# A change to a kernel

A Trainium2 kernel in raw Bass. Each change is traced through the code before it is run; then its result is given, and at the end why.

## The inputs

From the reference program:

~~~python
D_MODEL = 1024
BATCH = 1
SEQ = 512
DEPTH = 2
N_A_LAYERS = DEPTH // 2
N_B_LAYERS = DEPTH - N_A_LAYERS
CONV_WIDTH = 3
D_FF = 2816
N_HEADS = 8
QK_NOPE_DIM = 128
QK_ROPE_DIM = 64
V_HEAD_DIM = 128
Q_LORA_RANK = 512
KV_LORA_RANK = 256
ROPE_THETA = 10000.0
RMS_EPS = 1e-6
Q_BLOCK = 128
DEPTH_2 = 1
HEAD_DIM = 64
A_GROUPS = 4
A_WIDTH = A_GROUPS * HEAD_DIM
CHUNK = 128
B_HEADS = 6
B_WIDTH = B_HEADS * HEAD_DIM
DIL_PAIRS = ((128, 1), (512, 4), (2048, 16))
C_HEADS_PER_GROUP = 2
C_GROUPS = len(DIL_PAIRS)
C_HEADS = C_GROUPS * C_HEADS_PER_GROUP
C_WIDTH = C_HEADS * HEAD_DIM
C_DILATIONS = tuple(d for (w, d) in DIL_PAIRS for _ in range(C_HEADS_PER_GROUP))
N_OFFSETS = DIL_PAIRS[0][0] // DIL_PAIRS[0][1] + 1
MIX_WIDTH = A_WIDTH + B_WIDTH + C_WIDTH
IN_WIDTH = 2 * A_WIDTH + 3 * B_WIDTH + 3 * C_WIDTH
EPS = 1e-6
N_MOD = 6
_drawn_inputs = setup_inputs
def setup_inputs(seed=0):
    out = dict(first_inputs(seed))
    for name, value in second_inputs(seed + 1).items():
        if name != "x":
            out[name + "_2"] = value
    return out
def setup_inputs(seed=0):
    import zlib
    import numpy as np
    out = dict(_drawn_inputs(seed))
    spreads = {}
    factors = {'b_mix_norm': 8.0,
     'b_q_norm': 8.0,
     'kv_in_norm': 8.0,
     'kv_norm': 8.0,
     'ffn_norm': 2.939,
     'g_sgu_2': 5.374,
     'conv_b_2': 4.281,
     'b_sp_2': 2.811}
    for name, (base, spread) in spreads.items():
        noise = np.random.default_rng([zlib.crc32(name.encode()), seed]).standard_normal(out[name].shape)
        drawn = base * np.exp(spread * noise) if base else spread * noise
        out[name] = __import__('jax').numpy.asarray(drawn.astype(out[name].dtype))
    for name, factor in factors.items():
        out[name] = (out[name] * factor).astype(out[name].dtype)
    return out
~~~

## The kernel

This version passes the check below. Parts that the changes do not touch are left out, as marked.

~~~python
from contextlib import ExitStack
import numpy as np
import concourse.bass as bass
from concourse import mybir
F32 = mybir.dt.float32
F32R = mybir.dt.float32r
I32 = mybir.dt.int32
BF16 = mybir.dt.bfloat16
ACT = mybir.ActivationFunctionType
ALU = mybir.AluOpType
AX_X = mybir.AxisListType.X
P = 128
D = 1024
KD = D // P
S = 512
D_FF = 2816
FF = D_FF // P
# ... lines 18 to 24 left out
HD = 64
# ... lines 26 to 31 left out
BLK = 8
TILE = BLK * P
RAW = 4
SPL = 2
ADA = 3
CONV = 3
LINE = 4 * S
# ... lines 39 to 82 left out
def build(nc, w_tiles, ada_tiles, c_in, x_in, vec_in, const_in, rope_in, mask_in, gsgu_in, wsp_in, pos_in, out):
    T0, M0, DONE_T, DONE_M = schedule()
    NT = len(DONE_T)
    BY_DVE = halves(T0)
    V = vec_layout()
    C = const_layout()
    ctx = ExitStack()
    with ctx:
        def sb(name, shape, dt=F32, stack=ctx, align=32):
            return stack.enter_context(nc.sbuf_tensor(name, shape, dt, align_bytes=align))
        def sem(name):
            return ctx.enter_context(nc.semaphore(name))
# ... lines 95 to 98 left out
        gm = sb("gm", [P, 4, KD])
# ... lines 100 to 102 left out
        X = sb("X", [P, KD, S], align=LINE)
# ... lines 104 to 106 left out
        WH = [sb(f"WH{i}", [P, TILE], F32R, align=LINE) for i in range(SPL)]
        WL = [sb(f"WL{i}", [P, TILE], F32R, align=LINE) for i in range(SPL)]
# ... lines 109 to 113 left out
        SQ = sb("SQ", [P, 2, S])
# ... lines 115 to 123 left out
        HH = sb("HH", [P, FF, S], F32R, st, align=LINE)
        HL = sb("HL", [P, FF, S], F32R, st, align=LINE)
# ... lines 126 to 157 left out
        CB = sb("CB", [P, 4, S], F32, st)
# ... lines 159 to 168 left out
        VU = sb("VU", [P, 4, S], F32, st2)
# ... lines 170 to 184 left out
        MB = (AT[:, 0, :], SQ[:, 0, :], AT[:, 1, :], SQ[:, 1, :])
        PB = [SQ[:, 0, :], SQ[:, 1, :], RA[:, :], RB[:, :]]
        SB = (4, 5, 2, 3)
        PS = ctx.enter_context(nc.psum_tensor("ps", [P, 8 * S], F32))
        ps = [PS[:, i * S:(i + 1) * S] for i in range(8)]
# ... lines 190 to 196 left out
        s_pe = sem("s_pe")
        s_ev = sem("s_ev")
# ... lines 199 to 202 left out
        s_sq = sem("s_sq")
# ... lines 204 to 208 left out
        s_ssum = sem("s_ssum")
# ... lines 210 to 224 left out
        s_hl = sem("s_hl")
# ... lines 226 to 254 left out
        s_y2l = sem("s_y2l")
        s_z = sem("s_z")
        s_zb = sem("s_zb")
        s_ln = sem("s_ln")
        s_sp = sem("s_sp")
        s_r = sem("s_r")
        s_wa = sem("s_wa")
        s_w = sem("s_w")
        s_bo = sem("s_bo")
        s_cz = sem("s_cz")
        s_near = sem("s_near")
        s_cm = sem("s_cm")
        s_cp = sem("s_cp")
        s_crs = sem("s_crs")
        s_cn = sem("s_cn")
        s_ct = sem("s_ct")
# ... lines 271 to 276 stand in the diff
            first = V[name][0]
            return vec[:, first + i:first + i + 1] if isinstance(i, int) else vec[:, bass.ds(i + first, 1)]
        def cc(name):
            return cst[:, C[name][0]:C[name][0] + C[name][1]]
        def at(t, i):
            return t[:, i, :] if isinstance(i, int) else t[:, bass.ds(i, 1), :].rearrange("p a b -> p (a b)")
        def f32(ap):
            return ap.bitcast(F32)
        def low_done(t):
            mine = t in BY_DVE
            return (s_lov if mine else s_lo), sum((u in BY_DVE) == mine for u in range(t + 1))
        NORM_CHUNKS = [KD, KD, KD, KKV, KQ, KD, KD, KD, KD]
        N_A, N_F0, N_KV, N_LK, N_LQ, N_F1, N_FIN, N_F2, N_END = range(9)
        SQ0 = [sum(NORM_CHUNKS[:i]) for i in range(10)]
        APART = (N_FIN, N_F2, N_END)
        ACC0 = [sum(NORM_CHUNKS[:i]) - sum(n < i for n in APART) for i in range(10)]
# ... lines 293 to 303 left out
        def pair_half(t, p, half):
            return t[:, 2 * p:2 * p + 2, half * 2 * P:(half + 1) * 2 * P]
# ... lines 306 to 314 left out
        def both(banks, a, b):
            return PS[:, banks[0] * S:(banks[1] + 1) * S].rearrange("p (c s) -> p c s", s=S)[:, :, a:b]
        BANKS_Z, BANK_C, BANK_O = (0, 4), (3, 3, 0, 1), 7
        def class_banks(r):
            return PS[:, BANKS_Z[r % 2] * S:(BANKS_Z[r % 2] + 3) * S]
        def unit(u):
            first = BANKS_Z[u // 2 % 2] * S + u % 2 * (S + 2 * P)
            return PS[:, first:first + S + 2 * P]
        PAIR_END = [4 * c + 3 for c in range(B_HEADS // 2)]
        class Chain:
            def __init__(self, eng, s):
                self.eng, self.s, self.n, self.i, self.per = eng, s, 0, None, 0
            def enter(self, i, per):
                self.i, self.per, self.base = i, per, self.n
            def leave(self):
                assert self.n - self.base == self.per, (self.n - self.base, self.per)
# ... lines 331 to 334 left out
            def wait(self):
                self.eng.wait_ge(self.s, self.n if self.i is None else self.i * self.per + self.n)
# ... lines 337 to 339 left out
        def repeat(eng, times, body, chain=None, per=0, peel=0):
            def one(i):
                if chain:
                    chain.enter(i, per)
# ... lines 344 to 351 left out
            if chain:
                chain.n += times * per
        @block.sync
        def _(sp):
# ... lines 356 to 360 left out
            def load_ada(n, m):
                if m == 0:
                    sp.wait_ge(s_hl, FF * (n + 1))
# ... lines 364 to 370 left out
            for m in range(4):
                sp.dma_start(X[:, 2 * m:2 * m + 2, :], x_in[:, 2 * m:2 * m + 2, :]).then_inc(s_in[f"x{m}"], 16)
# ... lines 373 to 378 left out
            for t in range(RAW, NT):
# ... lines 380 to 385 left out
                for n in range(2):
                    down = t - T0[f"DN{n}"]
                    if down == 5:
                        load_ada(n, 0)
                    elif down >= 6 and down % 3 == 0 and down <= 3 * KD:
                        load_ada(n, down // 3 - 1)
                if t == T0["DN0"] + 3 * KD + 2:
                    sp.wait_ge(s_ada, ADA * KD)
                    for half in range(2):
                        sp.dma_start(trig[:, half, :], rope_in[half]).then_inc(s_in["rope"], 16)
            for m in range(KD):
                sp.wait_ge(s_fin, m + 1)
                sp.dma_start(out[:, m, :], X[:, m, :]).then_inc(s_out, 16)
            sp.wait_ge(s_out, 16 * KD)
        @block.gpsimd
        def _(pool):
            def lo(t, k):
# ... lines 403 to 405 left out
                nc.gpsimd.tensor_tensor(WL[k % SPL][:, :], raw[:, k, :], f32(WH[k % SPL][:, :]),
# ... lines 407 to 412 left out
            def lo_tiles(first, end):
                start = -(-first // RAW) * RAW
                for t in range(first, min(start, end)):
# ... lines 416 to 419 left out
                rounds = max(0, (end - start) // RAW)
                repeat(pool, rounds, four, peel=rounds)
                for t in range(start + rounds * RAW, end):
                    lo(t, t % RAW)
            lo_tiles(0, T0["IN2"] + SPL)
# ... lines 425 to 428 left out
            lo_tiles(T0["IN2"] + SPL, T0["UP2"] + SPL)
            modulated(E_F2)
            lo_tiles(T0["UP2"] + SPL, NT)
        @block.scalar
        def _(act):
            ch = Chain(act, s_act)
            act.dma_start(vec[:, 0:GAIN], vec_in[:, 0:GAIN]).then_inc(s_in["gain"], 16)
            def hi(t, i=0, per=0):
                slot = t % RAW
                act.wait_ge(s_raw[slot], i * (16 * per // RAW) + 16 * (t // RAW + 1))
                nc.scalar.activation(WH[t % SPL][:, :], raw[:, slot, :], ACT.Copy).then_inc(s_hi, 1)
            def ahead(t, i=0, per=0):
                if not isinstance(i, int) or t + i * per + SPL < NT:
                    act.wait_ge(s_pe, i * per + DONE_T[t])
                    hi(t + SPL, i, per)
            def apart():
                act.wait_ge(s_set, 1)
            def square(n, m, k, src):
                act.wait_ge(s_acc, m + (ACC0[n] - 1))
                nc.scalar.activation(SQ[:, k % 2, :], src, ACT.Square).then_inc(s_sq, 1)
            def token_root(n, dim=D):
                if n in APART:
                    act.wait_ge(s_ms, 1 + APART.index(n))
                else:
                    act.wait_ge(s_ssum, n + 1)
                nc.scalar.activation(nt[:, 2, :], nt[:, 0, :] if n in APART else ps[4][:, 0:4], ACT.Sqrt, bias=epsc[:, 0:1], scale=1.0 / dim)\
                    .then_inc(s_root, 1)
            def root(n, dim, dst):
                act.wait_ge(s_ssum, n + 1)
                nc.scalar.activation(dst[:, :], ps[4][:, :], ACT.Sqrt, bias=epsc[:, 0:1], scale=1.0 / dim)\
                    .then_inc(s_root, 1)
            def residual(phase, tiles_per_m, gname, n, second=False):
                per = 4 * tiles_per_m
                def body(i):
                    for k in range(4):
                        m = i * 4 + k
                        late = n in APART and m == KD - 1
# ... lines 466 to 471 stand in the diff
                            nc.scalar.activation(at(XH, m), at(X, m), ACT.Copy, scale=vcol(gname, m))\
                                .then_inc(s_xh, 1)
                        nc.scalar.activation(SQ[:, k % 2, :], at(X, m), ACT.Square).then_inc(s_sq, 1)
                        if second:
                            act.wait_ge(s_acc2, m + 1)
                            apart()
                            nc.scalar.activation(AT[:, k % 2, :], at(X, m), ACT.Square, scale=vcol("final", m))\
                                .then_inc(s_sq2, 1)
                        if late:
                            ahead(T0[phase] + (k + 1) * tiles_per_m - 1, i, per)
                repeat(act, KD // 4, body, peel=KD // 4 if n in APART else 0)
            def up(f, phase, bias):
                w = f"ffn_conv{f}"
                def newest_tap(M, i, dst, src, j):
                    act.wait_ge(s_ev, i * 4 + (M + 1))
                    apart()
                    nc.scalar.activation(dst[:, :], src[:, 2:S + 2], ACT.Copy, scale=vcol(w, j + 4 * FF))\
                        .then_inc(s_tap, 1)
                def hidden_hi(jj):
                    act.wait_ge(s_h, jj + (FF * f + 1))
                    apart()
                    nc.scalar.activation(at(HH, jj), CU[:, :], ACT.Copy).then_inc(s_hh, 1)
                def body(i):
                    for j in range(2):
                        t, M, jj = T0[phase] + 2 * j, M0[phase] + 2 * j, i * 2 + j
                        if j or not isinstance(i, int):
                            hidden_hi(jj - 1)
                        ahead(t, i, 4)
                        newest_tap(M, i, CG, TG, jj)
                        act.wait_ge(s_gc, jj + (FF * f + 1))
# ... lines 502 to 504 left out
                        ahead(t + 1, i, 4)
                        if j or not isinstance(i, int):
                            act.wait_ge(s_hl, jj + FF * f)
                        newest_tap(M + 1, i, CU, TU, jj + FF)
# ... lines 509 to 512 left out
                repeat(act, FF // 2, body, peel=1)
                hidden_hi(FF - 1)
            hi(0)
            act.wait_ge(s_in["gain"], 16)
            for m in range(KD):
                if m % 2 == 0:
                    act.wait_ge(s_in[f"x{m // 2}"], 16)
                nc.scalar.activation(XH[:, m, :], X[:, m, :], ACT.Copy, scale=vcol("a_mix", m)).then_inc(s_xh, 1)
            hi(1)
            for m in range(KD):
                if m >= 2:
                    act.wait_ge(s_acc, m - 1)
                nc.scalar.activation(SQ[:, m % 2, :], X[:, m, :], ACT.Square).then_inc(s_sq, 1)
                if m == 1:
                    ahead(T0["A_CH"])
            act.wait_ge(s_set, 1)
            act.wait_ge(s_in["vec"], 16)
            def a_ch(i):
                for k in range(4):
                    if isinstance(i, int) and k == 2:
                        root(N_A, D, rb)
                    if not isinstance(i, int) or k > 0:
                        ahead(T0["A_CH"] + k, i, 4)
            repeat(act, 4, a_ch, peel=1)
            def a_b(i):
                for k in range(4):
                    ahead(T0["A_B"] + k, i, 4)
# ... lines 540 to 548 left out
            ahead(T0["DKV"])
            root(N_KV, D, rb)
            for m in range(KD):
                nc.scalar.activation(QXH[:, m, :], X[:, m, :], ACT.Copy, scale=vcol("b_mix", m)).then_inc(s_xh, 1)
                if m % 4 == 3:
                    ahead(T0["DKV"] + 1 + m // 4)
            for k in range(KKV):
                act.wait_ge(s_ev, M0["DKV"] + k + 1)
                square(N_LK, k, k, CL[:, k, :])
            ahead(T0["DQ"])
            root(N_LK, KV_LORA, rbl)
            ahead(T0["DQ"] + 1)
# ... lines 561 to 563 left out
            ahead(T0["DQ"] + 2)
            for k in range(KQ):
                if k == KQ - 1:
                    ahead(T0["DQ"] + k)
                act.wait_ge(s_ev, M0["DQ"] + k + 1)
                square(N_LQ, k, k, QL[:, k, :])
            ahead(T0["UKV"])
            token_root(N_LQ, Q_LORA)
            ahead(T0["UKV"] + 1)
            for k in range(2, 4):
# ... lines 574 to 578 left out
                ahead(T0["UKV"] + k)
            for k in range(6):
                ahead(T0["UQ"] + k)
# ... lines 582 to 584 left out
            def block_exp(a):
                L = (block_a(a)[1] + 1) * P
# ... lines 587 to 592 left out
            def block_norm(b):
                L = (block_a(b)[1] + 1) * P
# ... lines 595 to 652 left out
            for k in range(22):
                ahead(T0["IN2"] + k)
# ... lines 655 to 659 left out
                if k == 5:
                    act.wait_ge(s_ev, M0["IN2"] + 4)
# ... lines 662 to 712 left out
            residual("DN2", 3, None, N_END)
            token_root(N_END)
        @block.vector
        def _(dve):
# ... lines 717 to 722 left out
            def add_square(n, m, k):
                dve.wait_ge(s_sq, m + (SQ0[n] + 1))
                if not (n == 0 and isinstance(m, int) and m == 0):
                    dve.wait_ge(s_acc, m + ACC0[n])
                v.tensor_tensor(acc[:, :], acc[:, :], SQ[:, k % 2, :], ALU.add).then_inc(s_acc, 1)
# ... lines 728 to 735 left out
            def product(M, i=0, per=0):
                dve.wait_ge(s_pe, i * per + DONE_M[M])
            def adaln(n, i, k):
                for q in range(ADA):
                    a = i * (4 * ADA) + (ADA * (KD * n + k) + q)
                    dve.wait_ge(s_ada_in[q], i * 64 + 16 * (KD * n + k + 1))
                    dst = mod[:, a:a + 1] if isinstance(a, int) else mod[:, bass.ds(a, 1)]
                    w = ADA_SLOT[q]
                    v.scalar_tensor_tensor(w, w, 1.0, crow, ALU.mult, ALU.mult, accum_out=dst).then_inc(s_ada, 1)
            def early_sums(n):
                at_end = APART.index(n)
                dve.wait_ge(s_early, 2 + at_end)
                if n == N_FIN:
                    ch.link(v.tensor_scalar(nt[:, 6, :], ps[5][:, 0:4], D * EPS, None, ALU.add))
                    ch.link(v.scalar_tensor_tensor(nt[:, 7, :], nt[:, 6, :], EPS, ps[5][:, 4:8], ALU.mult, ALU.add))
                else:
                    ch.link(v.tensor_copy(nt[:, 6, :], ps[5][:, 0:4]))
# ... lines 753 to 758 stand in the diff
                    for k in range(4):
                        m, M = i * 4 + k, M0[phase] + k
                        if modulation is not None:
# ... lines 762 to 767 stand in the diff
                            ins = v.tensor_tensor(at(X, m), bank, at(X, m), ALU.add)
                        else:
                            g = gm[:, gate, m:m + 1] if isinstance(m, int) else \
                                gm[:, gate, :][:, bass.ds(m, 1)]
                            ins = v.scalar_tensor_tensor(at(X, m), bank, g, at(X, m), ALU.mult, ALU.add)
                        ins.then_inc(s_ev, 1)
                        if phase == "OUT2" and m == 0:
                            low(T0["OUT2"] + 2, 0)
                        if gname:
                            lo_half(at(XH, m), at(XL, m), at(X, m), vcol(gname, m), (s_xh, m + (KD * e + 1)), s_xl)
                        if n in APART and m == KD - 1:
                            early_sums(n)
                            continue
                        add_square(n, m, k)
                        if second:
                            dve.wait_ge(s_sq2, m + 1)
                            dve.wait_ge(s_acc2, m + 2)
                            v.tensor_tensor(rbl[:, :], rbl[:, :], AT[:, k % 2, :], ALU.add).then_inc(s_acc2, 1)
                repeat(dve, KD // 4, body, peel=KD // 4 if n in APART else KD // 4 if phase == "WO" else 0)
            def conv(dst, src, w, j, chunks, last):
                ch.link(v.tensor_scalar(dst, src[:, 2:S + 2], vcol(w, j + 2 * chunks), None, ALU.mult))
                ch.link(v.scalar_tensor_tensor(dst, src[:, 1:S + 1], vcol(w, j + chunks), dst, ALU.mult, ALU.add))
                last(v.scalar_tensor_tensor(dst, src[:, 0:S], vcol(w, j), dst, ALU.mult, ALU.add))
            def low(t, i):
                dve.wait_ge(s_hi, i * 4 + (t + 1))
                v.tensor_tensor(WL[t % SPL][:, :], raw[:, t % RAW, :], f32(WH[t % SPL][:, :]),
                                ALU.subtract).then_inc(s_lov, 1)
            def up(f, phase, deferred):
                w = f"ffn_conv{f}"
                zero_pads()
                def evict(M, i, pad):
                    product(M, i, 4)
# ... lines 800 to 803 left out
                    ins.then_inc(s_ev, 1)
                def older_taps(dst, src, j, n, last):
                    dve.wait_ge(s_tap, n)
                    ch.link(v.scalar_tensor_tensor(dst[:, :], src[:, 1:S + 1], vcol(w, j + 2 * FF), dst[:, :],
                                                   ALU.mult, ALU.add))
                    last(v.scalar_tensor_tensor(dst[:, :], src[:, 0:S], vcol(w, j), dst[:, :], ALU.mult, ALU.add))
                def hidden_lo(jj):
                    dve.wait_ge(s_hh, jj + (FF * f + 1))
                    v.tensor_tensor(at(HL, jj), CU[:, :], f32(at(HH, jj)), ALU.subtract).then_inc(s_hl, 1)
                def body(i):
                    for j in range(2):
                        t, M, jj = T0[phase] + 2 * j, M0[phase] + 2 * j, i * 2 + j
                        taps = i * 4 + (2 * FF * f + 2 * j)
# ... lines 817 to 819 left out
                        low(t + SPL, i)
                        older_taps(CG, TG, jj, taps + 1, lambda ins: ins.then_inc(s_gc, 1))
                        evict(M + 1, i, TU)
                        low(t + 1 + SPL, i)
                        older_taps(CU, TU, jj + FF, taps + 2, ch.link)
                        dve.wait_ge(s_sg, jj + (FF * f + 1))
                        if deferred:
                            ins = v.tensor_tensor(CU[:, :], CU[:, :], CG[:, :], ALU.mult)
                        else:
                            ins = v.scalar_tensor_tensor(CU[:, :], CU[:, :], vcol("conv_b", jj + FF), CG[:, :],
                                                         ALU.add, ALU.mult)
                        ins.then_inc(s_h, 1)
                repeat(dve, FF // 2, body, ch, 6, peel=1)
                hidden_lo(FF - 1)
# ... lines 834 to 836 left out
            for m in range(KD):
                if m == 2:
                    low(0, 0)
                lo_half(XH[:, m, :], XL[:, m, :], X[:, m, :], vcol("a_mix", m), (s_xh, m + 1), s_xl)
# ... lines 841 to 844 left out
            v.tensor_copy(mask16[:, 0, :], cc("ident")).then_inc(s_m16, 1)
            v.tensor_copy(mask16[:, 1, :], cc("causal_neg")).then_inc(s_m16, 1)
            v.tensor_copy(mask16[:, 2, :], cc("strict_neg")).then_inc(s_m16, 1)
            inverse(N_A, rb)
            def a_ch(i):
                for k in range(2):
                    for half, dst in enumerate((CG, CU)):
                        M = M0["A_CH"] + 2 * k + half
                        product(M, i, 4)
                        v.tensor_tensor(dst[:, :], ps[M % 4][:, :], rb[:, :], ALU.mult).then_inc(s_ev, 1)
                    dve.wait_ge(s_ev, i * 4 + (M + 1))
# ... lines 856 to 858 left out
            def a_b(i):
                for k in range(4):
                    j, M = i * 4 + k, M0["A_B"] + k
                    product(M, i, 4)
                    v.tensor_tensor(CG[:, :], ps[M % 4][:, :], rb[:, :], ALU.mult).then_inc(s_ev, 1)
                    dve.wait_ge(s_ev, i * 4 + (M + 1))
# ... lines 865 to 877 left out
            def to_aux(aux, M):
                product(M)
                if aux >= 2:
                    dve.wait_ge(s_aux, aux - 1)
                v.tensor_copy(AT[:, aux % 2, :], ps[M % 4][:, :]).then_inc(s_ev, 1)
# ... lines 883 to 887 left out
            def rope_part(M, dst, scale, part):
# ... lines 889 to 897 left out
                else:
                    v.scalar_tensor_tensor(RA[:, :], x[:, :], scale, cos_t[:, :], ALU.mult, ALU.mult).then_inc(s_ev, 1)
                    dve.wait_ge(s_ev, M + 1)
                    ch.wait()
                    v.tensor_tensor(dst, RA[:, :], RB[:, :], ALU.add).then_inc(s_qk, 1)
# ... lines 903 to 910 left out
            for k in range(KKV):
                product(M0["DKV"] + k)
                v.tensor_tensor(CL[:, k, :], ps[(M0["DKV"] + k) % 4][:, :], rb[:, :], ALU.mult).then_inc(s_ev, 1)
# ... lines 914 to 916 left out
            v.tensor_tensor(AT[:, 0, :], ps[(M0["DKV"] + KKV) % 4][:, :], rb[:, :], ALU.mult).then_inc(s_ev, 1)
            dve.wait_ge(s_ssum, N_LK + 1)
# ... lines 919 to 926 left out
            def latent(k):
                product(M0["DQ"] + k)
                v.tensor_tensor(QL[:, k, :], ps[(M0["DQ"] + k) % 4][:, :], rb[:, :], ALU.mult).then_inc(s_ev, 1)
# ... lines 930 to 937 left out
            def key_rope(j):
# ... lines 939 to 945 left out
                else:
                    v.tensor_tensor(KR[:, :], RA[:, :], RB[:, :], ALU.add).then_inc(s_qk, 1)
                    ropes[0] += 1
            def latent_out(t, j):
                M = M0["UKV"] + 4 * t + j
                product(M)
                if t < 2:
                    v.tensor_copy(KN[:, 4 * t + j, :], ps[M % 4][:, :]).then_inc(s_ev, 1)
                else:
                    g = V_GROUP * (t - 2)
                    v.tensor_copy(VT[:, g:g + V_GROUP, j * P:(j + 1) * P],
                                  ps[M % 4][:, :].rearrange("p (h d) -> p h d", h=V_GROUP)).then_inc(s_ev, 1)
# ... lines 958 to 976 left out
            for h in range(HEADS):
                M = M0["UQ"] + HEADS // 2 + h
                product(M)
                v.tensor_copy(QN[:, h, :], ps[M % 4][:, :]).then_inc(s_ev, 1)
# ... lines 981 to 986 left out
            def block_max(a):
                L = (block_a(a)[1] + 1) * P
# ... lines 989 to 995 left out
            def block_copy(b):
                L = (block_a(b)[1] + 1) * P
# ... lines 998 to 1021 left out
            for half in range(2):
                v.memset(rbl[:, half * (S // 2):(half + 1) * (S // 2)], 0.0).then_inc(s_acc2, 1)
# ... lines 1024 to 1035 left out
            dve.wait_ge(s_ssum, N_FIN + 2)
# ... lines 1037 to 1039 left out
            v.scalar_tensor_tensor(nt[:, 1, :], ps[4][:, 0:4], EPS, nt[:, 1, :], ALU.mult, ALU.add).then_inc(s_ms, 1)
# ... lines 1041 to 1043 left out
            def modulated(e, nb0, row, shift, r):
                for m in range(KD + 1):
# ... lines 1046 to 1053 left out
                    if k >= 0 and k % 2 == 0:
                        dve.wait_ge(s_xh, KD * e + k + 1)
                        v.scalar_tensor_tensor(XL[:, k, :], MB[k % 4],
                                               mod[:, shift * KD + k:shift * KD + k + 1], f32(XH[:, k, :]),
                                               ALU.add, ALU.subtract).then_inc(s_xl, 1)
# ... lines 1059 to 1082 left out
            def in_tile(k):
                M = M0["IN2F"] + k - N_TOK
                if k in (3, 7):
                    first, dst = ((M0["IN2"], VU), (M0["IN2"] + 4, CB))[k // 4]
                    for n in range(4):
                        product(first + n)
                        v.tensor_copy(dst[:, n, :], ps[(first + n) % 4][:, :]).then_inc(s_ev, 1)
# ... lines 1090 to 1093 left out
                elif k < KEYS_AT:
                    product(M)
                    v.tensor_scalar(FT[:, k - N_TOK + 6, :], ps[M % 4][:, :], QK_SCALE if k < N_TOK + 3 else 1.0, None,
                                    ALU.mult).then_inc(s_ev, 1)
# ... lines 1098 to 1130 left out
            def softplus(b):
                N = S - STEPS_B[b][1] * P
                dve.wait_ge(s_ln, b + 1)
                v.scalar_tensor_tensor(EB[b % 5][:, :, 0:N], ZB[b % 6][:, :, 0:N], 0.0, EB[b % 5][:, :, 0:N],
                                       ALU.max, ALU.add).then_inc(s_sp, 1)
# ... lines 1136 to 1234 left out
        def _(pe):
            mm = nc.tensor.matmul
            def tile_ready(t, i=0, per=0):
                s, n = low_done(t)
                pe.wait_ge(s, i * per + n)
            def bank_free(M, i=0, per=0):
                if M >= 4:
                    pe.wait_ge(s_ev, i * per + (M - 3))
                elif not isinstance(i, int) or i > 0:
                    pe.wait_ge(s_ev, i * per + (M - 3))
# ... lines 1245 to 1250 left out
            def wide(t, M, i=0, per=0, before=None, src=(XH, XL), ready=True, within=None):
                if ready:
                    tile_ready(t, i, per)
                bank_free(M, i, per)
                for k in range(KD):
# ... lines 1256 to 1258 left out
                    if within is not None and k == 5:
                        sum_squares(within)
                last.then_inc(s_pe, 1)
            def two_tiles(t, M, before):
                tile_ready(t)
                tile_ready(t + 1)
                bank_free(M)
                bank_free(M + 1)
                for j, k in ((0, 0), (0, 1), (1, 0), (0, 2), (1, 1), (0, 3), (0, 4), (1, 2), (0, 5), (1, 3), (0, 6),
# ... lines 1268 to 1271 left out
                    if k == KD - 1:
                        last.then_inc(s_pe, 1)
# ... lines 1274 to 1278 left out
            def sum_squares(n):
                pe.wait_ge(s_acc, ACC0[n + 1])
                mm(ps[4][:, :], cc("ones"), acc[:, :], start=True, stop=True).then_inc(s_ssum, 1)
            def token_squares(src, col, bank=ps[4], signal=s_ssum):
                for n in range(4):
                    last = mm(bank[:, col + n:col + n + 1], src[:, n * P:(n + 1) * P], cc("ones")[:, 0:1],
                              start=True, stop=True)
                last.then_inc(signal, 1)
            def awake(count):
                for _ in range(count):
                    mm(ps[6][:, 0:3 * P], mask16[:, 0, :], mask16[:, :, :].rearrange("p a b -> p (a b)"),
                       start=True, stop=True)
            def spread(count, bank, row):
                pe.wait_ge(s_dg, count)
                for n in range(4):
                    last = mm(bank[:, n * P:(n + 1) * P], nt[:, row, n:n + 1].to_broadcast([P, P]), cc("ident"),
# ... lines 1295 to 1298 left out
            for _ in range(12):
                mm(ps[7][:, :], zeros[:, 0:P], zeros[:, 0:S], start=True, stop=True)
            def first_tile():
                def half(w, k):
                    return w[0][:, k * P:(k + 1) * P]
                pe.wait_ge(s_hi, 1)
                for k in range(KD + 3):
                    if k < KD:
                        pe.wait_ge(s_xh, k + 1)
                        mm(ps[0][:, :], half(WH, k), XH[:, k, :], start=k == 0, stop=False)
                    if 1 <= k <= KD:
                        pe.wait_ge(s_xl, k)
                        mm(ps[0][:, :], half(WH, k - 1), XL[:, k - 1, :], start=False, stop=False)
                    if k == 3:
                        tile_ready(0)
                    if k >= 3:
                        last = mm(ps[0][:, :], half(WL, k - 3), XH[:, k - 3, :], start=False, stop=k == KD + 2)
                last.then_inc(s_pe, 1)
            def low_last(t):
                def half(w, k):
                    return w[t % SPL][:, k * P:(k + 1) * P]
                pe.wait_ge(s_hi, t + 1)
                for k in range(KD):
                    mm(ps[t][:, :], half(WH, k), XH[:, k, :], start=k == 0, stop=False)
                    mm(ps[t][:, :], half(WH, k), XL[:, k, :], start=False, stop=False)
                tile_ready(t)
                for k in range(KD):
                    last = mm(ps[t][:, :], half(WL, k), XH[:, k, :], start=False, stop=k == KD - 1)
                last.then_inc(s_pe, 1)
            def a_ch(i):
                start = isinstance(i, int)
                for k in range(4):
# ... lines 1331 to 1334 left out
                    else:
                        if start and k == 2:
                            pe.wait_ge(s_in["const"], 16)
                        if start:
                            tile_ready(T0["A_CH"] + k)
                        else:
                            tile_ready(T0["A_CH"] + 4 + k, i - 1, 4)
# ... lines 1342 to 1347 left out
            def out_product(phase, src, ready):
                def body(i):
                    for k in range(4):
                        wide(T0[phase] + k, M0[phase] + k, i, 4, ready if k == 0 else None, src)
                repeat(pe, KD // 4, body)
            out_product("A_OUT", (MH, ML), lambda k: pe.wait_ge(s_yl, k + 1))
            def up(f, phase, e, n):
                def body(i):
                    start = isinstance(i, int)
                    for k in range(4):
                        if start:
                            tile_ready(T0[phase] + k)
                        else:
                            tile_ready(T0[phase] + 4 + k, i - 1, 4)
                        if start and n is None and k < 2:
                            if k == 0:
                                two_tiles(T0[phase], M0[phase], inputs(e))
                            continue
# ... lines 1366 to 1371 stand in the diff
                        M = M0[phase] + k
                        bank_free(M, i, 4)
                        for j in range(3):
                            t = T0[phase] + 3 * k + j
                            if isinstance(i, int):
                                tile_ready(t + 12 * i)
                            else:
                                tile_ready(t + 12, i - 1, 12)
                            n = min(BLK, FF - BLK * j)
                            pe.wait_ge(s_hl, FF * f + BLK * j + n)
                            for b in range(n):
                                c = BLK * j + b
                                last = dot(ps[M % 4][:, :], t, b, HH[:, c, :], HL[:, c, :], c == 0, c == FF - 1)
                            last.then_inc(s_pe, 1)
                repeat(pe, KD // 4, body, peel=1)
            up(0, "UP0", E_F0, N_F0)
            down(0, "DN0")
            def turn(aux, M):
                pe.wait_ge(s_ev, M + 1)
                if aux >= 2:
                    pe.wait_ge(s_auxev, aux - 1)
                for n in range(4):
                    last = nc.tensor.transpose(ps[5 + aux % 2][:, n * P:(n + 1) * P], AT[:, aux % 2, n::4], cc("ident"))
                last.then_inc(s_aux, 1)
            def token_dot(bank, t, blk, width, xh, xl, first, last):
                h = WH[t % SPL][:, blk * width:(blk + 1) * width]
                lo = WL[t % SPL][:, blk * width:(blk + 1) * width]
                mm(bank, xh, h, start=first, stop=False)
                mm(bank, xl, h, start=False, stop=False)
                return mm(bank, xh, lo, start=False, stop=last)
            def token_group(t0, m0, tiles, width, rows, ready=None):
                per = KD // tiles
                for tt in range(tiles):
                    tile_ready(t0 + tt)
                    def step(n, kk):
                        M, k = m0 + n, per * tt + kk
                        if k == 0:
                            bank_free(M)
# ... lines 1410 to 1413 left out
                    if tt < tiles - 1:
                        for kk in range(per):
                            for n in range(4):
                                last = step(n, kk)
                        last.then_inc(s_pe, 1)
                    else:
                        for n in range(4):
                            for kk in range(per):
                                last = step(n, kk)
                            last.then_inc(s_pe, 1)
# ... lines 1424 to 1429 left out
            for t in range(HEADS // 2):
                tile_ready(T0["UKV"] + t)
                for j in range(4):
                    M = M0["UKV"] + 4 * t + j
                    bank_free(M)
# ... lines 1435 to 1443 left out
                    last.then_inc(s_pe, 1)
                    if t == 0 and j == 2:
                        pe.wait_ge(s_acc, ACC0[N_LQ + 1])
                        token_squares(acc, 0)
                    if t == 1 and j == 1:
                        spread(1, ps[4], 4)
            for t in range(6):
                tile_ready(T0["UQ"] + t)
                for j in range(2):
                    M = M0["UQ"] + 2 * t + j
                    bank_free(M)
# ... lines 1455 to 1459 left out
                    last.then_inc(s_pe, 1)
            pe.wait_ge(s_qk, 1 + HEADS // 2)
            pe.wait_ge(s_ev, M0["UQ"] + HEADS // 2 + 2)
            pe.wait_ge(s_m16, 3)
            def attended(k, end):
                for k in range(k, end):
                    last = dot(ps[BANK_W][:, :], T0["WO"], k, OH[:, k, :], OL[:, k, :], k == 0, k == KD - 1)
                return last
            for a in range(BLOCKS_A + 4):
                if a == 2:
                    pe.wait_ge(s_ev, M0["WO"])
                if a < BLOCKS_A and a % 2 == 0:
                    for c in (a, a + 1):
# ... lines 1473 to 1476 left out
                        mm(bank[:, 0:L], QN[:, h, qb * P:L], KN[:, h, 0:L], start=True, stop=False)
                        mm(bank[:, L - P:L], mask16[:, 0, :], mask16[:, 1, :], start=False, stop=False,
                           skip_group_check=True)
                    for c in (a, a + 1):
                        h, qb = block_a(c)
                        L, half, bank = (qb + 1) * P, h % 2 * HD, ps[SB[c % 4]]
                        mm(bank[:, 0:L], QR[half:half + HD, h // 2, qb * P:L], KR[half:half + HD, 0:L],
                           start=False, stop=True).then_inc(s_s, 1)
                if a == BLOCKS_A:
                    tile_ready(T0["WO"])
# ... lines 1487 to 1510 left out
            attended(KD - 2, KD).then_inc(s_pe, 1)
# ... lines 1512 to 1522 left out
            pe.wait_ge(s_sq, SQ0[N_FIN + 1])
# ... lines 1524 to 1545 left out
            def products(b):
# ... lines 1547 to 1552 left out
                for i in range(2):
                    half = i * HD
                    mm(ps[BANK_Z[i]][:, 0:N], FT[half:half + HD, 9 + c, kb * P:(kb + 1) * P],
                       FT[half:half + HD, 6 + c, kb * P:S], start=True, stop=True)
                for i in range(2):
                    last = mm(ps[BANK_Z[i]][:, 0:P], mask16[:, 0, :], mask16[:, 2, :], start=False, stop=True,
                              skip_group_check=True)
                last.then_inc(s_z, 1)
            def suffix_sums(b):
# ... lines 1562 to 1566 left out
                for i in range(2):
                    bank = ps[BANK_R[i]]
                    if kb < 3:
                        mm(bank[:, (kb + 1) * P:S], cc("strict"), EB[(b - 1) % 5][:, i, 0:N - P], start=False, stop=True,
                           skip_group_check=True)
                    last = mm(bank[:, kb * P:S], cc("tri"), EB[b % 5][:, i, 0:N], start=kb == 3, stop=True,
                              skip_group_check=True)
                last.then_inc(s_r, 1)
            def values(b):
# ... lines 1576 to 1578 left out
                if b == 4:
                    pe.wait_ge(s_ev, M0["OUT2"])
                if b == 8:
                    pe.wait_ge(s_y2l, 2)
                for i in range(2):
                    half = i * HD
# ... lines 1585 to 1588 left out
            def window_logits(r):
                first = BANKS_Z[r % 2]
                for bank, mask in ((first, r), (first + 1, 4), (first + 2, r)):
                    mm(ps[bank], mask16[:, 0, :], MK[:, mask * S:(mask + 1) * S], start=True, stop=False,
                       skip_group_check=True)
                def far_keys(i):
                    rows = slice(i * HD, (i + 1) * HD)
                    return mm(ps[first + 2 * i], FT[rows, 0, r::4], FT[rows, 3, :],
                              start=False, stop=True, skip_group_check=True)
                def near_keys(i, g):
                    rows, at_g = slice(i * HD, (i + 1) * HD), i * 2 * P + (g - 1) * P
                    return mm(ps[first + 1][:, at_g:at_g + P], FT[rows, g, r::4], FT[rows, 3 + g, r::4],
                              start=False, stop=True, skip_group_check=True)
# ... lines 1602 to 1608 left out
            def block_of(n):
                return slice(n * P, (n + 1) * P)
            for k in range(n_in):
# ... lines 1612 to 1619 left out
                if k == 12:
                    pe.wait_ge(s_ws, 1)
                    pe.wait_ge(s_vn, 1)
                    for g in range(GROUPS):
                        last = mm(MIXED[g // 2][:, (g % 2) * 256:(g % 2) * 256 + 256]
# ... lines 1625 to 1627 left out
                if k == KEYS_AT:
                    pe.wait_ge(s_ev, M0["IN2F"] + KEYS_AT - N_TOK)
# ... lines 1630 to 1632 left out
            pe.wait_ge(s_ev, M0["OUT2"] - 1)
            gated()
            def class_turn(r):
                pe.wait_ge(s_cn, 2 * r + 2)
                first = BANKS_Z[r % 2]
                for n in range(12):
                    last = nc.tensor.transpose(ps[first + n // 4][:, n % 4 * P:(n % 4 + 1) * P],
                                               PC[(2 * r + n // 6) % 4][:, n % 6 * P:(n % 6 + 1) * P], cc("ident"))
                last.then_inc(s_ct, 1)
            def window_values(r):
# ... lines 1643 to 1647 left out
                for kb in range(4):
                    for i in range(2):
                        half = i * HD
                        mm(ps[BANK_C[r]][half:half + HD, 0:P], CV0[:, kb, half:half + HD], weights(i, kb),
                           start=kb == 0, stop=kb == 3, skip_group_check=True)
                for g in (1, 2):
                    for i in range(2):
                        half = i * HD
                        last = mm(ps[BANK_C[r]][half:half + HD, g * P:(g + 1) * P],
                                  CV12[:, r, (g - 1) * P + half:(g - 1) * P + half + HD], weights(i, 3 + g),
                                  start=True, stop=True, skip_group_check=True)
                last.then_inc(s_co, 1)
            def output(m, k, end):
                bank = ps[BANK_O if m == 0 else (M0["OUT2"] + m) % 4]
                for k in range(k, end):
# ... lines 1663 to 1665 left out
            for b in range(len(BESIDE) + 1, BLOCKS_B + 3):
                if b == BLOCKS_B + 2:
# ... lines 1668 to 1673 left out
                    continue
# ... lines 1675 to 1679 left out
            tile_ready(T0["OUT2"])
            tile_ready(T0["OUT2"] + 1)
# ... lines 1682 to 1692 left out
            output(0, 4, 5)
            window_values(2)
            class_turn(3)
            output(1, 0, 3)
            window_values(3)
            output(1, 3, 5)
            output(0, 5, KD).then_inc(s_pe, 1)
            output(1, 5, KD).then_inc(s_pe, 1)
            for m in range(2, KD):
                wide(T0["OUT2"] + m, M0["OUT2"] + m)
            pe.wait_ge(s_acc, ACC0[N_F2 + 1])
            token_squares(acc, 0, ps[5], s_early)
            awake(5)
            pe.wait_ge(s_sq, SQ0[N_F2 + 1])
            token_squares(SQ[:, 1, :], 0)
            awake(5)
# ... lines 1709 to 1720 stand in the diff
    C = const_layout()
    i = np.arange(P)
    c = np.zeros((P, C["width"]), np.float32)
    def put(name, a):
        c[:, C[name][0]:C[name][0] + C[name][1]] = a
    put("ident", i[:, None] == i[None, :])
    put("ones", 1.0)
    put("tri", i[:, None] >= i[None, :])
    put("causal_neg", np.where(i[None, :] <= i[:, None], 0.0, NEG))
    put("strict", i[:, None] < i[None, :])
    put("strict_neg", np.where(i[:, None] < i[None, :], 0.0, NEG))
    inv = (1.0 / (np.float32(THETA) ** (np.arange(0, ROPE, 2, dtype=np.float32) / np.float32(ROPE)))).astype(np.float32)
    ang = np.arange(S, dtype=np.float32)[:, None] * inv[None, :]
    row = i % 32
    sign = np.where(i % 64 < 32, 1.0, -1.0).astype(np.float32)
# ... lines 1736 to 1747 left out
def kernel(**inputs):
# ... lines 1749 to 1755 left out
    V = vec_layout()
# ... lines 1757 to 1768 left out
    def tiles(w, cols=None):
        w = w if cols is None else w[:, cols]
        kc, n = w.shape[0] // P, w.shape[1] // P
        t = w.reshape(kc, P, n, P).transpose(2, 0, 1, 3)
        if kc > BLK:
            pad = -kc % BLK
            t = np.concatenate([t, np.zeros((n, pad, P, P), t.dtype)], axis=1)
        t = t.reshape(-1, BLK, P, P).transpose(0, 2, 1, 3)
        return t.reshape(-1, P, TILE)
    def rows_first(w, cols, width):
        w = w[:, cols]
        per = BLK * P // width
        t = w.reshape(-1, per, P, w.shape[1] // width, width).transpose(3, 0, 2, 1, 4)
# ... lines 1782 to 1794 left out
    up_cols = interleave(0, D_FF, FF)
# ... lines 1796 to 1823 left out
~~~

## The check

Each version is built for the chip and then run in the instruction-level simulator with its race detector on. The run must end, and the outputs must be finite and agree with the reference within bounds. A version can fail by a data race, a semaphore race, a deadlock, NaN or inf, wrong values, a read of memory that it has not written, or a refusal by the build. The simulator fills memory that was never written with NaN and refuses most reads of bytes that still belong to an earlier tile.

## Change 1, to the kernel above

~~~diff
--- before.py
+++ after.py
@@ -271,6 +271,9 @@
         s_cc = sem("s_cc")
         s_co = sem("s_co")
         s_fin = sem("s_fin")
+        s_lefthalf = sem("s_lefthalf")
+        s_leftx = sem("s_leftx")
+        s_leftsq = sem("s_leftsq")
         s_out = sem("s_out")
         block = ctx.enter_context(nc.Block())
         def vcol(name, i):
@@ -466,6 +469,14 @@
                         for j in range(tiles_per_m - late):
                             ahead(T0[phase] + k * tiles_per_m + j, i, per)
                         act.wait_ge(s_acc, m + (ACC0[n] - 1))
+                        if n == N_END and late:
+                            half = S // 2
+                            ahead(T0[phase] + (k + 1) * tiles_per_m - 1, i, per)
+                            act.wait_ge(s_leftx, 1)
+                            nc.scalar.activation(SQ[:, k % 2, 0:half], X[:, m, 0:half], ACT.Square).then_inc(s_leftsq, 1)
+                            act.wait_ge(s_ev, m + (M0[phase] + 1))
+                            nc.scalar.activation(SQ[:, k % 2, half:S], X[:, m, half:S], ACT.Square).then_inc(s_sq, 1)
+                            continue
                         act.wait_ge(s_ev, m + (M0[phase] + 1))
                         apart()
                         if gname:
@@ -753,6 +764,14 @@
             def whole_sums(n):
                 dve.wait_ge(s_ssum, n + 2)
                 v.tensor_tensor(nt[:, 0, :], nt[:, 6, :], ps[4][:, 0:4], ALU.add).then_inc(s_ms, 1)
+            def halved(M, g):
+                half = S // 2
+                dve.wait_ge(s_lefthalf, 1)
+                v.scalar_tensor_tensor(X[:, KD - 1, 0:half], ps[M % 4][:, 0:half], g, X[:, KD - 1, 0:half],
+                                       ALU.mult, ALU.add).then_inc(s_leftx, 1)
+                product(M)
+                v.scalar_tensor_tensor(X[:, KD - 1, half:S], ps[7][:, half:S], g, X[:, KD - 1, half:S],
+                                       ALU.mult, ALU.add).then_inc(s_ev, 1)
             def residual(phase, tiles_per_m, e, gname, n, gate=None, modulation=None, second=False, last=None):
                 per = 4 * tiles_per_m
                 def body(i):
@@ -762,6 +781,10 @@
                             adaln(modulation, i, k)
                         if last is not None and m == KD - 1:
                             last()
+                        if n == N_END and m == KD - 1:
+                            halved(M0[phase] + m, gm[:, gate, m:m + 1])
+                            early_sums(n)
+                            continue
                         product(M, i, per)
                         bank = ps[BANK_O if phase == "OUT2" and m == 0 else BANK_W if phase == "WO" and m == 0 else M % 4][:, :]
                         if gate is None:
@@ -1366,6 +1389,37 @@
                         wide(T0[phase] + k, M0[phase] + k, i, 4, inputs(e) if start and k == 0 else None, ready=False,
                              within=n if start and k == 0 else None)
                 repeat(pe, FF // 2, body, peel=1)
+            def down_halves(f, phase):
+                half = S // 2
+                for m in range(KD):
+                    M = M0[phase] + m
+                    banks = (ps[M % 4], ps[7] if m == KD - 1 else ps[M % 4])
+                    bank_free(M)
+                    for j in range(3):
+                        t = T0[phase] + 3 * m + j
+                        tile_ready(t)
+                        n = min(BLK, FF - BLK * j)
+                        pe.wait_ge(s_hl, FF * f + BLK * j + n)
+                        def part(b, w, x, q, first, last):
+                            cols = slice(q * half, (q + 1) * half)
+                            return mm(banks[q][:, cols], w[t % SPL][:, b * P:(b + 1) * P], x[:, BLK * j + b, cols],
+                                      start=first, stop=last, skip_group_check=True)
+                        if m == KD - 1 and j == 2:
+                            for q in range(2):
+                                for b in range(n):
+                                    part(b, WH, HH, q, False, False)
+                                    part(b, WH, HL, q, False, False)
+                                    last = part(b, WL, HH, q, False, b == n - 1)
+                                if q == 0:
+                                    last.then_inc(s_lefthalf, 1)
+                        else:
+                            for b in range(n):
+                                end = j == 2 and b == n - 1
+                                for w, x in ((WH, HH), (WH, HL), (WL, HH)):
+                                    for q in range(2):
+                                        last = part(b, w, x, q, j == 0 and b == 0 and w is WH and x is HH and (q == 0 or m == KD - 1),
+                                                    end and w is WL)
+                        last.then_inc(s_pe, 1)
             def down(f, phase):
                 def body(i):
                     for k in range(4):
@@ -1709,12 +1763,17 @@
             spread(3, ps[4], 4)
             awake(9)
             up(2, "UP2", E_F2, None)
-            down(2, "DN2")
+            down_halves(2, "DN2")
             pe.wait_ge(s_acc, ACC0[N_END + 1])
             token_squares(acc, 0, ps[5], s_early)
-            awake(5)
+            pe.wait_ge(s_leftsq, 1)
+            for n in range(2):
+                mm(ps[4][:, n:n + 1], SQ[:, 1, n * P:(n + 1) * P], cc("ones")[:, 0:1], start=True, stop=True)
+            awake(3)
             pe.wait_ge(s_sq, SQ0[N_END + 1])
-            token_squares(SQ[:, 1, :], 0)
+            for n in range(2, 4):
+                last = mm(ps[4][:, n:n + 1], SQ[:, 1, n * P:(n + 1) * P], cc("ones")[:, 0:1], start=True, stop=True)
+            last.then_inc(s_ssum, 1)
             awake(5)
             spread(4, ps[4], 4)
 def constants():
~~~

### Trace

1. The hunks in order.
- Semaphores: `s_lefthalf`, `s_leftx`, `s_leftsq` are added.
- ACT `residual`: for `n == N_END and late`, the square of X chunk 7 into SQ slot 1 is split into two column halves.
- DVE: new `halved` adds the gated product to X chunk 7 in halves, from `ps[M % 4]` columns 0:256 and `ps[7]` columns 256:512.
- DVE `residual`: at m = 7 of N_END it calls `halved`, then `early_sums`, then continues.
- PE: new `down_halves` replaces `down(2, "DN2")`, with 256-column matmuls.
- PE tail: the token squares into `ps[4]` are split 2 + 2 columns, with `awake(3)` on `ps[6]` between them.

2. Semaphores. Each new one has one increment, at one place outside any hardware loop, and one wait for 1: `s_lefthalf` PE to DVE, `s_leftx` DVE to ACT, `s_leftsq` ACT to PE. No second increment can meet those waits. The Trainium skill gives 256 semaphores per core. The total is partly in left-out lines; three more is a small growth.

3. PE accumulation for m = 0..6. `banks` is the same bank twice. At j = 0, b = 0, the WH·HH matmul of q = 0 has start=True on columns 0:256, and q = 1 has start=False on 256:512. Does q = 1 add onto old data? The Trainium skill's PSUM page says a `first_mm` matmul clears the bits of the whole 2 KiB bank on the quadrants written, and a matmul without it overwrites where the bit is clear. q = 1 is the next instruction, so it finds clear bits and overwrites. A start on q = 1 would also come before any second write to q = 0, so omitting it is harmless. Later matmuls in both halves add. Each half receives three products for every b of j = 0, 1, 2 (8 + 8 + 6 = 22 = FF).

4. m = 7. `q == 0 or m == KD - 1` gives start to both halves, in different banks: `ps[M % 4]` and `ps[7]`. At j = 0 and 1 both halves accumulate interleaved. At j = 2, q = 0 runs all 6 blocks × 3 products with first=False, ending in `last.then_inc(s_lefthalf, 1)`; then q = 1 runs on `ps[7]`. `last` is rebound, so `last.then_inc(s_pe, 1)` falls on the final q = 1 matmul and no instruction gets both increments. The columns of `ps[7]` that are read, 256:512, are all written from a start.

5. Counts of `s_pe`. There is one per j, 3 per m, 24 in all, as in `down`, so `DONE_T` and `DONE_M` still hold. `tile_ready(t)` with a literal t uses `low_done(t)`, the count over the tiles to t that are on the same side of `BY_DVE` as t; the peeled first trip of `down` used the same form. The waits `FF * f + BLK * j + n` with f = 2 give 52, 60, 66: the same numbers as before. Weights are read from `w[t % SPL]`, and t runs T0 + 3m + j in order.

6. Is `ps[7]` free? `bank_free(M)` is meant for the reader of `ps[M % 4]`. The printed users of bank 7 are the warm-up matmuls on PE itself and BANK_O = 7 for OUT2's m = 0, whose reader is the DVE residual with `s_ev`. PE has waited for `s_ev >= M - 3` of DN2 chunk 7, and `s_ev` is raised by DVE over its in-order work, far past OUT2's first eviction. Attention and modulation users stand partly in left-out lines, but their results feed XH/XL of UP2 and then HH/HL, which PE awaits. Between UP2 and the end the printed lines put `awake` in `ps[6]` and squares in `ps[4]`, `ps[5]`. Closed.

7. Bank conflict. DVE reads `ps[M % 4]` after `s_lefthalf`; the increment is on the last matmul into that bank. The Trainium skill says matmuls start and complete in program order, so j = 0, 1 and all of q = 0 have landed. PE then writes only bank 7. DVE reads bank 7 after `product(M)`, the last matmul of chunk 7. Then PE writes 5, 6 and 4, none of them being read by DVE at that time: `early_sums` reads bank 5 only after `s_early`.

8. DVE operands. `v.scalar_tensor_tensor(X[:, KD - 1, 0:half], ps[...], g, X..., ...)` has one PSUM and one SBUF tensor input, all fp32 from partition 0, with g the same `gm` column form as the replaced line. The old branch `if gate is None` is no longer asked; DN2's gate argument is in a left-out call, so an integer gate is taken from `gm[:, gate, m:m + 1]` being wanted, not proved. `i` is a Python int since N_END is in APART and peel = KD // 4, so `M0[phase] + m` is a number. The conditions for `adaln` and `last()` still stand before the new branch. The s_ev total stays one per m.

9. ACT branch. The moved `ahead` has t + i·per = T0 + 11 + 12 = T0 + 23. With DN2 as the last phase that tile is NT − 1, and NT + 1 < NT is false, so it emits nothing; moving it can neither stall nor change `s_hi`. The wait `s_acc >= 7 + ACC0 - 1` stays in front: six adds are done, m = 0..5, including m = 5, the last reader of SQ slot 1. The dropped `apart()` waits for `s_set >= 1`, already met by this queue at its start.

10. X and SQ halves. ACT's first square reads X[:, 7, 0:256] after `s_leftx`, which is attached to the DVE write. Meanwhile DVE writes X[:, 7, 256:512]: disjoint columns. ACT's second square waits for `s_ev >= M0 + 8`, carried by the second DVE write. The first writes SQ[:, 1, 0:256], the second 256:512. `s_sq` still rises by one, and reaches SQ0[N_END + 1] only with the second square.

11. PE tail. Columns n = 0, 1 read SQ[:, 1, 0:256] after `s_leftsq`; n = 2, 3 read 256:512 after `s_sq`. PE reading the first half while ACT writes the second touches disjoint bytes. Each matmul into `ps[4]` has start=True, which clears bits and not data, so columns 0 and 1 survive the later starts. `last.then_inc(s_ssum, 1)` is one increment, as `token_squares` gave, and `whole_sums` sees all four columns, since PE completes in order. Old readers of `ps[4]` from `spread(3, ps[4], 4)` precede UP2's inputs.

12. Could a cycle form? PE finishes DN2 needing only `s_hl`, tiles and `s_ev` up to chunk 3's eviction at m = 7. DVE reaches `halved` after the m = 6 add, which needs ACT's m = 6 square, which needs `s_ev` of m = 6. ACT then waits for `s_leftx`, DVE for `product(M)`, both fed by work already issued. After that PE needs seven adds (`ACC0[N_END + 1]`), all before `halved`; DVE waits in `early_sums` for PE's `s_early`, which does not need `s_leftsq`. No cycle.

13. Later overwrite of X chunk 7 by the final scaling follows the root, which follows `s_ssum`, which follows both `s_leftsq` and `s_sq`; so both ACT reads are finished.

14. Weighing. No fault was found. The riskiest new access is the PE write to `ps[7]`, closed by `bank_free(M)` standing far past OUT2's eviction; the residual doubt is the left-out gate argument and the left-out users of bank 7. The forecast is that the version passes.

Verdict before the run: it passes the check (chance of passing: 88 in 100).

### Result

The version passed the check. It also gave the right result on a Trainium2 chip.

## Why change 1 passed

A near version failed with a data race:

~~~text
PsumBankConflict: PSUM bank conflict (core 0): DVE READ(ps) and the earlier PE WRITE(ps) both use PSUM bank 7, partitions 0-31, and nothing orders them: the earlier instruction is PE instruction #7980 and engine DVE is only synchronized with PE instructions through #7962.
Prior Instruction I-11214 :  PE Matmult out=[dt.float32@ps_set+3840:[[4096, 128], [1, 256]]] in=[dt.float32r@HH_set+11008:[[11264, 128], [1, 256]], dt.float32r@WL0_set+640:[[1024, 128], [1, 128]]] start_tensor_calc=False stop_tensor_calc=True tile_size=(128, 128) tile_position=(0, 0)  update:S[s_pe]++1
[cut]
~~~

From that version to this one:

~~~diff
--- before.py
+++ after.py
@@ -783,5 +783,5 @@
                             last()
                         if n == N_END and m == KD - 1:
-                            halved(M, gm[:, gate, m:m + 1])
+                            halved(M0[phase] + m, gm[:, gate, m:m + 1])
                             early_sums(n)
                             continue
~~~

The tightest place is the second read in `halved`: DVE reads `ps[7][:, half:S]`, and only `product(M)` orders it after PE's last q = 1 matmul. `product(M)` waits for `DONE_M[M]`.

In `residual`, the local `M` is `M0[phase] + k`, without `i * 4`. The ordinary path makes up for that with `product(M, i, per)`, but `halved` calls `product(M)` with i = 0. At m = 7, k is 3, so the near version's `halved(M, ...)` waited for chunk 3. The first half still came out ordered, because M % 4 is the same bank for both values and `s_lefthalf` guards it.

The message fits: #7980 carries `s_pe`, and its output offset 3840 is 7·512 + 256. DVE was synchronized through #7962, exactly 18 earlier; q = 1 has 6 blocks × 3 products = 18 matmuls, so #7962 is the q = 0 matmul that raises `s_lefthalf`.

`halved(M0[phase] + m, ...)` makes the wait cover chunk 7. The deciding rule stands in the Trainium skill's PSUM page and in the message: accesses by two engines to one bank and quadrant must be ordered. In `down_halves`, giving chunk 7's halves separate banks also lets DVE read the left one while PE writes bank 7.

The trace in hindsight. The forecast was right. Step 7 decided it: the left read follows `s_lefthalf`, the right read follows `product(M)` for chunk 7. Step 8 noted `M0[phase] + m` but only as a number; it did not set it against the local `M`, which is four lower at m = 7.

Step 3 is right that q = 1 needs no start, but its ground for "so omitting it is harmless" is wrong: for m = 0 to 6 the omission is required. A start on q = 1 would clear the whole bank's bits, and the next q = 0 matmul would overwrite the first product.

Steps 6 and 8 rested partly on left-out lines, the other users of bank 7 and the gate argument. The pass settles both for the simulator; the right result on the chip agrees.

To carry over. When a loop's last trip is split out into a helper that waits by a product index, check that the index includes the trip's full offset and not only the position within the unrolled group. A matching bank number modulo four can hide the error on one access and leave another unordered.
